# A change to a kernel

A Trainium2 kernel in raw Bass. Each change is traced through the code before it is run; then its result is given, and at the end why.

## The inputs

From the reference program:

~~~python
D_MODEL = 1024
BATCH = 1
SEQ = 2048
DEPTH = 1
RW_HEADS = 8
RW_HEAD_DIM = 64
RW_WIDTH = RW_HEADS * RW_HEAD_DIM
DECAY_LORA = 64
AAA_LORA = 64
GATE_LORA = 128
GN_EPS = 64e-5
NSA_HEADS = 8
NSA_KV_HEADS = 2
NSA_HEAD_DIM = 64
NSA_WIDTH = NSA_HEADS * NSA_HEAD_DIM
NSA_KV_WIDTH = NSA_KV_HEADS * NSA_HEAD_DIM
CMP_BLOCK = 32
CMP_STRIDE = 16
SEL_BLOCK = 64
N_SELECT = 8
WINDOW = 512
Q_BLOCK = 128
N_NSA_BRANCH = 3
FORCE_SCORE = 1e6
NEG_INF = -1e30
N_GROUPS = 4
EXPERTS_PER_GROUP = 8
N_EXPERTS = N_GROUPS * EXPERTS_PER_GROUP
TOP_K = 2
D_EXPERT = 512
ROW_BLOCK = 128
PLE_DIM = 256
NORM_EPS = 1e-6
RW_SIZES = (RW_WIDTH, RW_WIDTH, RW_WIDTH, DECAY_LORA, AAA_LORA, GATE_LORA)
REST_SIZES = (NSA_WIDTH, NSA_KV_WIDTH, NSA_KV_WIDTH, NSA_KV_WIDTH, NSA_KV_WIDTH,
              NSA_KV_WIDTH, NSA_KV_WIDTH, N_NSA_BRANCH * NSA_HEADS, D_MODEL, D_MODEL)
RW_IN = 3 * RW_WIDTH + DECAY_LORA + AAA_LORA + GATE_LORA
kernel_name = 'hybrid_rwkv7_nsa_hiermoe_block'
~~~

The reference program's inputs, by name, type and shape:

~~~text
x: float32 [1, 2048, 1024]
p: float32 [1, 1, 2048, 256]
g_mix: float32 [1, 1024]
w_in: float32 [1, 1024, 5144]
mu_shift: float32 [1, 1792]
rw_w0: float32 [1, 512]
rw_w2: float32 [1, 64, 512]
rw_a0: float32 [1, 512]
rw_a2: float32 [1, 64, 512]
rw_g2: float32 [1, 128, 512]
rw_k_k: float32 [1, 512]
rw_k_a: float32 [1, 512]
rw_r_k: float32 [1, 8, 64]
rw_ln_w: float32 [1, 512]
rw_ln_b: float32 [1, 512]
cmp_pos_k: float32 [1, 32, 64]
cmp_pos_v: float32 [1, 32, 64]
cmp_k_w1: float32 [1, 2048, 64]
cmp_k_w2: float32 [1, 64, 64]
cmp_v_w1: float32 [1, 2048, 64]
cmp_v_w2: float32 [1, 64, 64]
nsa_gate_b: float32 [1, 24]
w_up_rwkv: float32 [1, 512, 1024]
w_up_nsa: float32 [1, 512, 1024]
w_out: float32 [1, 1024, 1024]
g_ffn: float32 [1, 1024]
w_group: float32 [1, 1024, 4]
b_group: float32 [1, 4]
w_router: float32 [1, 1024, 32]
b_router: float32 [1, 32]
w_exp_gate_up: float32 [1, 32, 1024, 1024]
w_exp_down: float32 [1, 32, 512, 1024]
w_ple_proj: float32 [1, 256, 1024]
g_ple_norm: float32 [1, 1024]
g_ple_gate_in: float32 [1, 1024]
w_ple_gate: float32 [1, 1024, 1024]
g_final: float32 [1024]
~~~

## The kernel

This version passes the check below. Parts that the changes do not touch are left out, as marked.

~~~python
from contextlib import ExitStack
import math
import numpy as np
import concourse.bass as bass
from concourse import mybir
F32 = mybir.dt.float32
F32R = mybir.dt.float32r
I32 = mybir.dt.int32
ALU = mybir.AluOpType
ACT = mybir.ActivationFunctionType
AX = mybir.AxisListType
P = 128
D = 1024
S = 2048
DC = D // P
NT = S // P
# ... lines 17 to 23 left out
NSA_HEADS, KV_HEADS = 8, 2
Q_PER_KV = NSA_HEADS // KV_HEADS
# ... lines 26 to 33 left out
SLOPES = [2.0 ** (-8.0 * (h + 1) / NSA_HEADS) for h in range(NSA_HEADS)]
# ... lines 35 to 40 left out
class Chain:
# ... lines 42 to 53 left out
        self.before, self.per = self.n, per
        self.base, self.n = i * per + self.n, 0
    def end(self, trips):
        assert self.n == self.per, (self.n, self.per)
        self.base, self.n = 0, self.before + trips * self.per
class Stage:
# ... lines 60 to 63 left out
    def ps(self, name, shape, dt=F32):
        return self.ctx.enter_context(self.nc.psum_tensor(f"{self.name}_{name}", shape, dt))
# ... lines 66 to 97 left out
def build_identity(pool, ident, seen):
    pool.memset(ident[:, :], 0.0).then_inc(seen, 1)
# ... lines 100 to 102 left out
CH = P
# ... lines 104 to 116 left out
class Fill:
    def __init__(self):
# ... lines 119 to 126 left out
        self.at = {job: n for n, job in enumerate(self.jobs)}
        for n, job in enumerate(self.jobs):
            table = self.turn_no if job[0] == "turn" else self.tile_no
# ... lines 130 to 140 left out
        at = self.first[lead]
# ... lines 142 to 145 left out
        for upto, goal in ((SLOTS * (QCH - 1) - 4, self.first[self.at[("cols", 1, N_RW)]]),
# ... lines 147 to 149 left out
            n, begin, done = upto - done, at, upto
            for s in range(n):
                end = begin + (goal - begin) * (s + 1) // n
# ... lines 153 to 163 left out
def stage_front(nc, A, Z, x_t, early):
    H = RW_HEADS
    F = Fill()
# ... lines 167 to 170 left out
    with ExitStack() as ctx:
        st = Stage(nc, ctx, "fr")
# ... lines 173 to 207 left out
        ident = st.sb("ident", [P, P])
# ... lines 209 to 238 left out
        flat = lambda t: t.rearrange("p h t -> p (h t)")
# ... lines 240 to 245 left out
        def width(j):
            return N_GATE if j == GATE_TILE else P
# ... lines 248 to 263 left out
        def _(sync):
            def load_w(m):
# ... lines 266 to 271 left out
                sync.dma_start(w_raw[:, m % 2, :, 0:width(j)], W[:, :, col:col + width(j)]).then_inc(w_in[m % 2], 16)
# ... lines 273 to 289 left out
            def ended(n, kind, q, j):
# ... lines 291 to 295 left out
                sync.dma_start(rows[:, q * QT:(q + 1) * QT], zs[0:width(j), m % ZS, :]).then_inc(z_out[m % ZS], 16)
# ... lines 297 to 435 left out
        def _(pe):
# ... lines 437 to 479 left out
            def mean(c):
                pe.wait_ge(o_ok, c + 1)
                pe.matmul(cb[:, 0, :], average[:, :], flat(o[:, c % 2, :, :]), start=True, stop=True).then_inc(mean_made, 1)
# ... lines 483 to 551 left out
            def chunk(c):
# ... lines 553 to 653 left out
                for i in range(PAIRS):
                    dst = [eb[s * HD:(s + 1) * HD, 0, i * HD:(i + 1) * HD] for s in range(2)]
# ... lines 656 to 663 left out
                for i in range(PAIRS):
                    dst = [xb[s * HD:(s + 1) * HD, 0, i * CH:(i + 1) * CH] for s in range(2)]
# ... lines 666 to 692 left out
        def _(act):
            a = Chain(act, acted)
            def high(m):
# ... lines 696 to 701 left out
                act.copy(w_h[:, m % 2, :, 0:cols_].bitcast(F32R), w_raw[:, m % 2, :, 0:cols_]).then_inc(wh_ok, 1)
            def square(q, t):
# ... lines 704 to 706 left out
                act.activation(junk[:, :], x_t[:, t, :], ACT.Square, accum_out=stat[:, 0, t:t + 1]).then_inc(squares, 1)
# ... lines 708 to 710 left out
            def ended(n, kind, q, j):
                act.wait_ge(filled, n + 1)
                if kind == "turn":
                    t, h = j // 2, j % 2
                    if q:
                        act.copy(x_t[:, t, 4 * h * P:4 * (h + 1) * P], fb[:, n % 2, :]).then_inc(turn_kept, 1)
                        return
                    act.copy(hT_h[:, 4 * h:4 * h + 4, t * P:(t + 1) * P].bitcast(F32R), by4(fb[:, n % 2, :])).then_inc(turn_h, 1)
# ... lines 719 to 722 left out
                if ROW_Q <= j * P < ROW_Q + NSA_W:
                    act.activation(zs[:, m % ZS, :], fb[:, n % 2, :], ACT.Copy, scale=q_scale[:, j - ROW_Q // P:j - ROW_Q // P + 1]).then_inc(tile_out, 1)
                else:
                    act.copy(zs[0:width(j), m % ZS, :], fb[0:width(j), n % 2, :]).then_inc(tile_out, 1)
# ... lines 727 to 732 left out
            def split(q, c):
# ... lines 734 to 739 left out
                act.copy(hT_h[:, c, :].rearrange("p (a t) -> p a t", a=QCH).bitcast(F32R), x_t[:, :, c * P:(c + 1) * P]).then_inc(split_h, 1)
# ... lines 741 to 745 left out
            def center_square(c):
# ... lines 747 to 749 left out
                act.activation(flat(tt[:, :, :]), flat(o[:, c % 2, :, :]), ACT.Square).then_inc(sqo_ok, 1)
            def decays(c):
# ... lines 752 to 760 left out
                for i in range(PAIRS):
                    ins = act.activation(aa[:, i, :], cb[:, 1, i * P:(i + 1) * P], ACT.Sigmoid, bias=par[:, A0, i:i + 1])
# ... lines 763 to 766 left out
                act.activation(flat(sq[:, :, :]), flat(kk[:, :, :]), ACT.Square).then_inc(sq_ok, 1)
            def gate(c):
# ... lines 769 to 771 left out
                act.copy(flat(go[:, c % 2, :, :]), cb[:, 0, :]).then_inc(go_ok, 1)
            def norm_roots(c, post):
# ... lines 774 to 779 left out
                if post >= 0:
                    ins = act.activation(nv[:, 1, :], cb[:, 1, CH:2 * CH], ACT.Sqrt, bias=eps[:, 0:1], scale=1.0 / HD)
                ins.then_inc(nv_ok, 1)
            def exps(c):
# ... lines 784 to 787 left out
                act.activation(flat(e2[:, :, :]), flat(cm[:, :, :]), ACT.Exp, scale=DECAY_SCALE)
                act.activation(flat(cm[:, :, :]), flat(cm[:, :, :]), ACT.Exp, scale=-DECAY_SCALE)
                act.activation(flat(el[:, :, :]), flat(sg[:, :, :]), ACT.Exp, scale=-DECAY_SCALE)
                if c >= 2:
                    act.wait_ge(s_ok, c)
                act.activation(dec[:, c % 2, :, :], dec_t[:, :, :], ACT.Exp, scale=-DECAY_SCALE).then_inc(ex_ok, 1)
# ... lines 794 to 814 left out
            def chunk(c):
# ... lines 816 to 818 left out
                for n, src in enumerate((xb[:, 0, :], xb[:, 1, :], eb[:, 0, :])):
                    act.wait_ge(turned, 3 * c + n + 1)
                    act.copy(flat(tok[:, n, :, :]), src).then_inc(tok_ok, 1)
# ... lines 822 to 833 left out
                for i, at in ((0, 0), (2, 0), (1, B32)):
                    act.copy(C64[quad(i), :, at:at + B32], by32(eb[quad(i), 1, 0:H * B32])).then_inc(c1_ok, 1)
# ... lines 836 to 839 left out
                for i in (1, 3):
                    act.copy(X2[quad(i), :, :], by32(xb[quad(i), 1, 0:H * B32])).then_inc(x2_ok, 1)
                slot()
                act.wait_ge(i2_made, c + 1)
                act.copy(C64[quad(1), :, 0:B32], by32(eb[quad(1), 1, 0:H * B32])).then_inc(c2_ok, 1)
# ... lines 845 to 849 left out
                act.copy(X3[half(1), :, :], by64(xb[half(1), 1, :])).then_inc(x3_ok, 1)
                slot()
                act.wait_ge(w_made, c + 1)
                act.copy(flat(Wt[:, :, :]), cb[:, 1, :]).then_inc(wt_ok, 1)
# ... lines 854 to 861 left out
                act.copy(flat(o[:, k, :, :]), xb[:, 0, :]).then_inc(o_ok, 1)
# ... lines 863 to 870 left out
            act.activation(nv[:, 1, :], cb[:, 1, CH:2 * CH], ACT.Sqrt, bias=eps[:, 0:1], scale=1.0 / HD).then_inc(nv_ok, 1)
        @block.vector
        def _(dve):
            v = Chain(dve, vec)
            wide = lambda t, n: t.rearrange("p (i o) -> p i o", o=1).to_broadcast([t.shape[0], t.shape[1], n])
            per = lambda n: wide(par[:, n, :], CH)
            def low(m):
# ... lines 878 to 880 left out
                cols_ = width(F.jobs[tile_at[m]][2])
# ... lines 882 to 920 left out
            def shift_2(c):
                v.link(dve.tensor_tensor(sh[:, :, :], sh[:, :, :], wide(mu[:, :], CH), ALU.mult))
# ... lines 923 to 927 left out
            def center(c):
                dve.wait_ge(mean_made, c + 1)
                dve.tensor_tensor(flat(o[:, c % 2, :, :]), flat(o[:, c % 2, :, :]), cb[:, 0, :], ALU.subtract).then_inc(cen_ok, 1)
            def cumulate(c):
                dve.wait_ge(lw_ok, c + 1)
                v.link(dve.tensor_tensor_scan(flat(cum[:, :, :]), flat(reset[:, :, :]), flat(sg[:, :, :]), 0.0, ALU.mult, ALU.add))
# ... lines 934 to 981 left out
            def bonus_out(c):
                dve.wait_ge(rk_made, c + 1)
                v.link(dve.tensor_tensor(flat(bonus[:, c % 2, :, :]), cb[:, 0, :], flat(sh[:, 8:12, :]), ALU.mult))
# ... lines 985 to 1045 left out
            def chunk(c):
# ... lines 1047 to 1051 left out
                for s in range(2):
                    own = slice(s * HD, (s + 1) * HD)
                    ins = dve.tensor_tensor(mid[own, :, own], state[own, :, :], wide(dec[own, k, 0, :], HD), ALU.mult)
# ... lines 1055 to 1077 left out
                dve.transpose(flat(D2[:, 1, :, :]), flat(D2[:, 0, :, :])).then_inc(d1_ok, 1)
# ... lines 1079 to 1112 left out
                dve.tensor_copy(flat(U[:, :, :]), cb[:, 0, :]).then_inc(u_ok, 1)
# ... lines 1114 to 1125 left out
                dve.tensor_tensor(state[:, :, :], state[:, :, :], wide(dec[:, k, 1, :], HD), ALU.mult).then_inc(s_ok, 1)
# ... lines 1127 to 1139 left out
            scale_keys(NCH + 1, NCH - 1)
            affine(NCH - 1)
            add_bonus(NCH - 1)
            gated(NCH - 1)
CMP_BLOCK, CMP_STRIDE, SEL_BLOCK, N_SELECT, WINDOW = 32, 16, 64, 8, 512
N_CMP = (S - CMP_BLOCK) // CMP_STRIDE + 1
N_SEL = S // SEL_BLOCK
# ... lines 1147 to 1152 stand in the diff
            "act": {"exp": 2.1, "exps": -8.15, "turn_p": -3.05, "out": -0.1, "back": 2.25, "turn_y": 5.25, "take": 1.95},
            "dve": {"mask": 0.1, "scores": -10.1, "inverse": -8.1, "select": 0.25, "totals": 1.2},
            "pool": {"normalise": -3.6, "add_heads": -2.9, "open": -0.15, "choose": 2.35, "bias": -2.7, "add": 2.7, "take_q": -0.05}}
    SHORT = {"pe": {"weigh": 2.35, "score": 0.7, "scores": -9.55, "turn_p": -4.3, "out": -0.65, "back": 2.3, "turn_y": 5.4},
             "act": {"exp": 1.7, "exps": -8.6, "turn_p": -4.35, "out": -0.55, "back": 2.4, "turn_y": 5.65, "take": 2.5},
             "dve": {"mask": 0.2, "scores": -10.05, "inverse": -8.5, "select": 2.4, "totals": -0.6},
             "pool": {"normalise": -7.35, "add_heads": -2.8, "open": -0.05, "choose": 3.85, "bias": -1.45, "add": 2.2, "take_q": 1.4}}
    SPREAD = {"first_from": 0, "first_to": -0.1, "second_from": -0.1, "second_to": 3.4, "local_from": 2.8, "local_to": -0.25, "short_local_from": -0.2, "short_local_share": 0.57, "short_after": 1.1, "short_before": 2.25}
    def __init__(self):
# ... lines 1162 to 1164 left out
        for n, (t, g) in enumerate(pairs):
# ... lines 1166 to 1168 left out
        self.at = {unit: u for u, unit in enumerate(self.units)}
        self.first, self.block = [], []
        for u, (t, g, b) in enumerate(self.units):
            self.first.append(len(self.block))
            if self.in_halves(u):
                for heads in ((0, 1), (2, 3)):
                    self.block += [(u, heads, tuple(range(kb, min(kb + 2, t + 1)))) for kb in range(0, t + 1, 2)]
            else:
                self.block += [(u, tuple(range(Q_PER_KV)), (kb,)) for kb in range(self.low(u), t + 1)]
        self.n = len(self.block)
        self.first.append(self.n)
        f = self.first
        self.small = self.at[WINDOW // P + 1, KV_HEADS - 1, SEL] + 1
        self.runs_at, self.run_end, self.begin, self.last = {}, [], [], []
        total = 0
# ... lines 1184 to 1193 stand in the diff
                    begin = max(begin, step if part else self.last[u - 1])
                for i, (h, at, wide) in enumerate(runs):
                    step = max(begin + i * max(end - begin, 1) / len(runs), self.taken(u, h, at, wide) - 1)
                    assert step < self.needed(u, h)
                    self.runs_at.setdefault(step, []).append((total, u, h, at, wide, at + wide == width))
                    if i == part == 0:
                        self.begin.append(step)
                    total += 1
            self.last.append(step)
            self.run_end.append(total)
        self.out_step = [0] * len(pairs)
        later = self.n + 2 * self.FRONTS_APART
        for n in reversed(range(len(pairs))):
            t, g = pairs[n]
            u = self.at[t, g, SEL]
            later = min(self.begin[u] - (self.TABLE_STEPS if self.reused(u) else 7 if t else 6), later - self.FRONTS_APART)
# ... lines 1210 to 1212 left out
        cut = f[self.at[RUN // P - 1, 0, WIN]]
# ... lines 1214 to 1224 left out
        for n, (t, g) in enumerate(pairs):
# ... lines 1226 to 1236 left out
            put(max(self.begin[self.at[t, g, SEL]], out + 6), "bias", t, g, engines=("pool",))
            if g == 0 and t + 2 < NT:
                put(self.last[self.at[t + 2, 1, SEL]], "take_q", t, 0, engines=("pool",))
        for u, (t, g, b) in enumerate(self.units):
            put(f[u + 1], "back", t, 2 * g + b, engines=("pe", "act"))
            put(f[u + 1], "add", t, 2 * g + b, engines=("pool",))
            put(self.needed(u, Q_PER_KV - 1), "totals", t, 2 * g + b, engines=("dve",))
# ... lines 1244 to 1246 left out
        for step in sorted(self.runs_at):
# ... lines 1248 to 1257 left out
        for before, after in zip(pairs, pairs[1:]):
# ... lines 1259 to 1266 left out
    def y_home(self, t):
        return t % self.Y_RING if t >= RUN // P else (1, 4, 3, 2, 0, 1, 4, 3)[t]
# ... lines 1269 to 1271 left out
    def width(self, u):
        return (self.units[u][0] + 1 - self.low(u)) * P
    def home(self, u):
# ... lines 1275 to 1277 left out
        return 1 if b == SEL else 0, RUN * (u // 2 % 2) if b == SEL and t < RUN // P else 0
    def in_halves(self, u):
        t, _, b = self.units[u]
        return b == SEL and t >= RUN // P
    def half(self, u):
        return (self.units[u][0] + 2) // 2
    def needed(self, u, h):
        return self.first[u] + (h // 2 * self.half(u) if self.in_halves(u) else 0)
    def taken(self, u, h, at, wide):
        side, column = self.home(u)
        need = 0
        for v in range(u):
            other, start = self.home(v)
            end = min(column + at + wide, start + self.width(v))
            if other == side and max(column + at, start) < end:
                blocks = (end - start + P - 1) // P
                need = max(need, self.needed(v, h) + ((blocks + 1) // 2 if self.in_halves(v) else blocks))
        return need
    def table_free(self, u):
        column, ends = self.home(u)[1], [0]
        for v in range(u):
            start = self.home(v)[1]
            if self.units[v][2] == SEL and max(column, start) < min(column + self.width(u), start + self.width(v)):
                ends.append(self.run_end[v])
        return max(ends)
    def reused(self, u):
        return 4 <= u < len(self.units) and self.in_halves(u)
# ... lines 1305 to 1311 left out
    def place_of_runs(self, u):
# ... lines 1313 to 1320 left out
        if self.in_halves(u - 1):
            return f[u - 1] + spread["local_from"], f[u - 1] + self.half(u - 1) + spread["local_to"]
        if u > self.at[RUN // P, KV_HEADS - 1, SEL]:
# ... lines 1324 to 1329 left out
def stage_nsa(nc, A, Z, shared, early):
    G, R = KV_HEADS, Q_PER_KV
    outer = ExitStack()
    with outer:
        kp = Stage(nc, outer, "at")
        k_hi, k_lo = (kp.sb(n, [P, 2, G, S]) for n in ("k_hi", "k_lo"))
# ... lines 1336 to 1339 left out
        ident = kp.sb("ident", [P, P])
        KINDS = ((ROW_KW, ROW_VW), (ROW_KS, ROW_VS))
        F = Plan()
        WK = WINDOW + P
# ... lines 1344 to 1349 left out
        qf = take(QF * R * P).rearrange("p (k h t) -> p k h t", k=QF, h=R)
        t_cmp, keep_t, force_t = take(256), take(64), take(64)
        t_win, rows_ok = kp.sb("t_win", [P, WK]), kp.sb("rows_ok", [P, 1])
        overlap, pair = kp.sb("overlap", [P, N_SEL]), kp.sb("pair", [P, HD])
        q_raw = kp.sb("q_raw", [P, G, R, P])
        q_s = kp.sb("q_s", [P, 2, G, R, P])
        q_in, q_high, q_ok = (kp.lasting_sem(n, Z["whole"]) for n in ("q_in", "q_high", "q_ok"))
        qf_in = [kp.lasting_sem(f"qf_in{k}", Z["whole"]) for k in range(QF)]
        def q_rows(t, g):
            return Z["z"][ROW_Q + g * R * HD:ROW_Q + (g + 1) * R * HD, :].rearrange("(h d) s -> d h s", d=HD)[:, :, t * P:(t + 1) * P]
# ... lines 1360 to 1368 left out
        def split_q(pool, o):
# ... lines 1370 to 1374 left out
            pool.tensor_copy(whole(q_s, every).bitcast(F32R), raw(every)).then_inc(q_high, 1)
            pool.wait_ge(q_high, o + 1)
            pool.tensor_tensor(whole(q_s, rest).bitcast(F32R), raw(rest), whole(q_s, rest), ALU.subtract).then_inc(q_ok, 1)
            pool.wait_ge(q_ok, o + 1)
        with ExitStack() as ctx:
# ... lines 1380 to 1392 left out
            acc = st.ps("acc", [P, 2, 512])
            out = st.ps("out", [P, 512])
            tp = st.ps("tp", [P, 4, 512])
            gp = st.ps("gp", [P, NT * N_GATE])
# ... lines 1397 to 1432 left out
            def _(pool):
                build_identity(pool, ident, id_ok)
# ... lines 1435 to 1443 left out
                step(pool.iota(t_win[:, :], [[1, WK]], base=-WINDOW, channel_multiplier=-1, allow_small_or_imprecise_dtypes=True))
                masked(t_win[:, :], [[-1, WK]], WINDOW, 1, NEG)
                masked(t_win[:, :], [[1, WK]], -1, -1, NEG)
# ... lines 1447 to 1469 left out
            def _(pe):
                def turn_v(n):
# ... lines 1472 to 1474 left out
                    for t in range(4):
                        ins = pe.transpose(tp[:, n % 4, t * P:(t + 1) * P],
                                           v_raw[:, n // 4, (n % 4 * 4 + t) * P:(n % 4 * 4 + t + 1) * P], ident[:, :])
# ... lines 1478 to 1506 left out
                for t in range(NT):
                    ins = pe.transpose(gp[:, t * N_GATE:(t + 1) * N_GATE], g_raw[:, t * P:(t + 1) * P],
                                       ident[0:N_GATE, 0:N_GATE])
                ins.then_inc(g_made, 1)
            @block.scalar
            def _(act):
                def high(i):
                    br, g = i // G, i % G
                    act.wait_ge(in_k[i], 32)
                    act.copy(k_hi[:, br, g, :].bitcast(F32R), key_rows(i)).then_inc(k_high, 1)
# ... lines 1517 to 1522 left out
                for a in range(2):
                    act.copy(pos_p[:, a:a + 1], out[0:HD, POS + a:POS + a + 1]).then_inc(pos_ok, 1)
                def hidden(a):
                    act.wait_ge(hid_made, a + 1)
                    act.wait_ge(pos_ok, a + 1)
                    for g in range(G):
                        act.activation(hid[:, a, g, :], acc[0:HD, a, g * P:g * P + N_CMP], ACT.Gelu_apprx_tanh,
                                       bias=pos_p[:, a:a + 1]).then_inc(hid_ok, 1)
                def values(n):
                    act.wait_ge(turned, n + 1)
                    act.copy(v2[:, n // 4, n % 4 * 4:n % 4 * 4 + 4, :, 0:HD].bitcast(F32R),
# ... lines 1534 to 1548 left out
            def _(dve):
                def low(i):
                    br, g = i // G, i % G
                    dve.wait_ge(k_high, i + 1)
                    dve.tensor_tensor(k_lo[:, br, g, :].bitcast(F32R), key_rows(i), k_hi[:, br, g, :], ALU.subtract).then_inc(k_ok, 1)
# ... lines 1554 to 1575 left out
        with ExitStack() as ctx:
            st = Stage(nc, ctx, "aq")
            pc, pct = st.sb("pc", [P, R, P]), st.sb("pct", [P, R, P])
            cst = st.sb("cst", [P, 3, R])
            imp, heads_sum = st.sb("imp", [P, N_SEL]), st.sb("heads_sum", [P, P])
            SELS = 6
            sel = st.sb("sel", [P, SELS, N_SEL])
            top = st.sb("top", [P, 8])
            tg = st.sb("tg", [P, S])
            sc_even, sc_odd = st.sb("sc_even", [P, R, WK]), st.sb("sc_odd", [P, R, S])
            UR = 8
            least, total = st.sb("least", [P, UR, 2, R]), st.sb("total", [P, UR, R])
            weight = st.sb("weight", [P, R])
            PT = 3
# ... lines 1590 to 1596 stand in the diff
                st.sem(n) for n in ("s_made", "s_read", "exp_ok", "turned", "hi_ok", "lo_ok", "pv_made", "ot_ok"))
            misc_made, misc_read, cexp_ok, inv_ok, pc_ok, imp_ok, sel_ok, tg_ok, y_ok, vec = (
                st.sem(n) for n in ("misc_made", "misc_read", "cexp_ok", "inv_ok", "pc_ok", "imp_ok", "sel_ok",
                                    "tg_ok", "y_ok", "vec"))
            added, picked, opened, tot_ok, pool_vec = (st.sem(n) for n in ("added", "picked", "opened", "tot_ok", "pool_vec"))
            y_homes = [y[:, k, :, :, :] for k in range(Y)] + [
                t_sel[:, k * NSA_W:(k + 1) * NSA_W].rearrange("p (g h d) -> p g h d", g=G, h=R) for k in range(2)]
            y_of = lambda t: y_homes[F.y_home(t)]
            room_o = pct[:, :, :].rearrange("p h t -> p (h t)")[:, 0:R * HD + N_SEL]
            room_b = oT[:, :, :].rearrange("p h t -> p (h t)")[:, 0:R * HD]
            by_head = lambda a: a[:, 0:R * HD].rearrange("p (h d) -> p h d", h=R)
            wide_heads = lambda a: a.rearrange("p (h o) -> p h o", o=1).to_broadcast([P, R, HD])
            gate_of = lambda t, g, b: gates[:, t, 3 * R * g:3 * R * (g + 1)].rearrange("p (h b) -> p b h", b=3)[:, b, :]
            y_out = st.lasting_sem("y_out", Z["whole"])
            block = st.block()
            flat = lambda a: a.rearrange("p h t -> p (h t)")
            order = lambda t: NT - 1 - t
            front_no = lambda t, g: G * order(t) + g
            def sc_of(u):
                side, column = F.home(u)
                return (sc_even, sc_odd)[side][:, :, column:column + F.width(u)]
# ... lines 1618 to 1625 left out
            def _(pool):
# ... lines 1627 to 1637 left out
                def normalise(t, g):
                    f = front_no(t, g)
                    pool.wait_ge(inv_ok, f + 1)
                    pool.tensor_tensor(pc[:, :, 0:N_CMP], pc[:, :, 0:N_CMP],
                                       cst[:, 2, :].rearrange("p (h o) -> p h o", o=1).to_broadcast([P, R, N_CMP]),
                                       ALU.mult).then_inc(pc_ok, 1)
                def add_heads(t, g):
# ... lines 1645 to 1648 left out
                    for h in range(2, R):
                        pool.wait_ge(added, (R - 1) * f + h - 1)
                        pool.tensor_tensor(total_p, total_p, pct[0:N_CMP, h, :], ALU.add).then_inc(added, 1)
                pv = Chain(pool, pool_vec)
                def open_y(t, g):
# ... lines 1654 to 1657 left out
                    pv.link(pool.tensor_tensor(imp[:, :], room_o[:, R * HD:R * HD + N_SEL], keep_t[:, at], ALU.mult))
# ... lines 1659 to 1667 left out
                def choose(t, g):
# ... lines 1669 to 1672 left out
                    pool.tensor_scalar(sel[:, f % SELS, :], imp[:, :], HIGHEST, NEG, ALU.is_lt, ALU.mult).then_inc(sel_ok, 1)
                def add(t, j):
# ... lines 1675 to 1677 left out
                    pv.link(pool.tensor_tensor(weight[:, :], total[:, u % UR, :], gate_of(t, g, 1 if b == SEL else 2), ALU.mult))
# ... lines 1679 to 1685 left out
                def bias(t, g):
# ... lines 1687 to 1691 left out
                    if F.table_free(u):
                        pool.wait_ge(s_read, F.table_free(u))
# ... lines 1694 to 1700 left out
                for kind, t, g in F.pool:
# ... lines 1702 to 1711 left out
                    if kind == "bias":
                        bias(t, g)
# ... lines 1714 to 1716 left out
            def _(pe):
                def misc_free(n):
                    pe.wait_ge(misc_read, n)
                def event(kind, t, k):
                    n = F.misc[kind, t, k]
                    if kind == "scores":
# ... lines 1723 to 1725 left out
                        for h in range(R):
                            ins = pe.matmul(misc[:, h * P:h * P + N_CMP], qf[own, order(t) % QF, h, :], kcmp[own, 0:N_CMP], start=True, stop=True)
                    if kind == "turn_p":
                        pe.wait_ge(pc_ok, front_no(t, k) + 1)
                        misc_free(n)
                        for h in range(R):
                            ins = pe.transpose(misc[0:N_CMP, h * P:(h + 1) * P], pc[:, h, 0:N_CMP], ident[:, :])
                    if kind == "out":
                        misc_free(n)
                        pe.wait_ge(added, (R - 1) * (front_no(t, k) + 1))
                        pe.matmul(misc[:, R * HD:R * HD + N_SEL], heads_sum[0:N_CMP, :], overlap[0:N_CMP, :], start=True, stop=True)
                        for h in range(R):
                            ins = pe.matmul(misc[:, h * HD:(h + 1) * HD], pct[0:N_CMP, h, :], vcmp[0:N_CMP, k, :], start=True, stop=True)
                    if kind == "back":
                        pe.wait_ge(ot_ok, F.at[t, k // 2, k % 2] + 1)
                        misc_free(n)
                        for h in range(R):
                            ins = pe.matmul(misc[:, h * HD:(h + 1) * HD], oT[:, h, :], pair[:, :], start=True, stop=True)
                    if kind == "turn_y":
                        pe.wait_ge(y_ok, F.at[t, G - 1, SEL] + 1)
                        misc_free(n)
                        for c in range(NSA_W // P):
                            ins = pe.transpose(misc[:, c * P:(c + 1) * P], y_of(t)[:, c // 2, 2 * (c % 2):2 * (c % 2) + 2, :]
                                               .rearrange("p h d -> p (h d)"), ident[:, :])
                    ins.then_inc(misc_made, 1)
                def turn(n):
# ... lines 1752 to 1775 stand in the diff
                    t, g, b = F.units[u]
                    pe.wait_ge(lo_ok, n + 1)
                    if n == F.first[u] and u:
                        pe.wait_ge(ot_ok, u)
                    wide = len(heads) * P
                    for j, kb in enumerate(kbs):
                        for p in (p_hi, p_lo):
                            ins = pe.matmul(o_bank[:, heads[0] * P:heads[0] * P + wide], v2[:, b, kb, g, :].bitcast(F32R),
                                            flat(p[:, n % PT, :, :])[:, j * wide:(j + 1) * wide].bitcast(F32R),
                                            start=kb == F.low(u) and p is p_hi, stop=kb == t and p is p_lo)
# ... lines 1786 to 1796 left out
            def _(act):
                def event(kind, t, k):
                    f = front_no(t, k)
                    n = F.misc.get((kind, t, k))
                    if kind == "exps":
                        act.wait_ge(misc_read, F.misc["scores", t, k] + 1)
                        for h in range(R):
                            ins = act.activation(pc[:, h, 0:N_CMP], pc[:, h, 0:N_CMP], ACT.Exp, scale=-1.0,
                                                 bias=cst[:, 0, h:h + 1], accum_out=cst[:, 1, h:h + 1])
                        ins.then_inc(cexp_ok, 1)
                    if kind == "turn_p":
# ... lines 1808 to 1810 left out
                        act.copy(flat(pct[0:N_CMP, :, :]), misc[0:N_CMP, :]).then_inc(misc_read, 1)
                    if kind == "out":
                        act.wait_ge(misc_made, n + 1)
                        act.copy(room_o, misc[:, 0:R * HD + N_SEL]).then_inc(misc_read, 1)
                    if kind == "back":
                        act.wait_ge(misc_made, n + 1)
                        act.copy(room_b, misc[:, 0:R * HD]).then_inc(misc_read, 1)
                    if kind == "turn_y":
                        act.wait_ge(misc_made, n + 1)
                        if order(t):
                            act.wait_ge(y_out, 16 * order(t))
                        act.copy(flat(yT[:, :, :]), misc[:, :]).then_inc(misc_read, 1)
                        act.wait_ge(misc_read, n + 1)
                        act.dma_start(Z["yn"].rearrange("(c p) s -> p c s", p=P)[:, :, t * P:(t + 1) * P],
                                      yT[:, :, :]).then_inc(y_out, 16)
                def exp(i, u, h, at, wide):
# ... lines 1827 to 1839 stand in the diff
                        act.wait_ge(y_ok, u)
                    act.copy(flat(oT[:, :, :]), o_bank[:, :]).then_inc(ot_ok, 1)
                for kind, *what in F.act:
                    if kind == "hi":
                        high(*what)
                    elif kind == "exp":
                        exp(*what)
                    elif kind == "take":
# ... lines 1848 to 1852 left out
            def _(dve):
                v = Chain(dve, vec)
                def compressed_scores(n, t, g):
                    dve.wait_ge(misc_made, n + 1)
                    for h in range(R):
                        ins = dve.tensor_tensor_reduce(
                            out=pc[:, h, 0:N_CMP], in0=misc[:, h * P:h * P + N_CMP],
                            in1=t_cmp[:, P - t * (P // CMP_STRIDE):P - t * (P // CMP_STRIDE) + N_CMP],
                            scale=-SLOPES[g * R + h], scalar=HIGHEST, op0=ALU.add, op1=ALU.min, accum_out=cst[:, 0, h:h + 1])
# ... lines 1862 to 1869 left out
                def select(t, g):
                    dve.wait_ge(imp_ok, front_no(t, g) + 1)
                    v.link(dve.max(top[:, :], imp[:, :]))
                    dve.match_replace(imp[:, :], top[:, :], imp[:, :], HIGHEST).then_inc(picked, 1)
                def totals(t, j):
                    u = F.at[t, j // 2, j % 2]
                    dve.wait_ge(exp_ok, R * (u + 1))
                    dve.reciprocal(total[:, u % UR, :], total[:, u % UR, :]).then_inc(tot_ok, 1)
# ... lines 1878 to 1884 left out
                        select(t, k)
                    if kind == "totals":
                        totals(t, k)
                def mask(i, u, h, at, wide):
                    t, g, b = F.units[u]
                    dve.wait_ge(s_made, i + 1)
                    if b == SEL:
                        dve.wait_ge(tg_ok, front_no(t, g) + 1)
# ... lines 1893 to 1911 stand in the diff
                        low(*what)
                    elif kind == "mask":
                        mask(*what)
                    else:
                        event(kind, *what)
N_GROUPS, PER_GROUP = 4, 8
N_EXPERTS = N_GROUPS * PER_GROUP
# ... lines 1919 to 1922 left out
def stage_mix(nc, A, Z, keep):
    lg = keep["lg"]
    with ExitStack() as ctx:
        st = Stage(nc, ctx, "mx")
# ... lines 1927 to 1941 left out
        ident, stat = st.sb("ident", [P, P]), st.sb("stat", [P, 2, 4])
        ups, outs = st.ps("ups", [P, 2, 2, TW]), st.ps("outs", [P, TB, 2, 512])
        tp, lps = st.ps("tp", [P, 512]), st.ps("lps", [P, 512])
# ... lines 1945 to 2026 left out
        def _(pool):
            build_identity(pool, ident, id_ok)
# ... lines 2029 to 2038 left out
        def _(pe):
# ... lines 2040 to 2065 left out
            def turn(m, half):
                pe.wait_ge(xn_ok, m + 1)
                pe.wait_ge(ht_ok, 2 * m + half)
                for c in range(HALF):
                    ins = pe.transpose(tp[:, c * P:(c + 1) * P], xn[:, (half * HALF + c) * P:(half * HALF + c + 1) * P], ident[:, :])
# ... lines 2071 to 2105 left out
        def _(act):
            def up_highs(d):
                act.wait_ge(w_in[d % RAW], 32 * (d // RAW + 1))
                act.copy(up_h[:, :, :, column(d)].bitcast(F32R), up_slot(d)).then_inc(up_high, 1)
            def wo_highs(c):
                act.wait_ge(w_in[c % RAW], 32 * (DC // RAW) + 16 * (c // RAW + 1))
                act.copy(wo_h[:, c, :].bitcast(F32R), slots[c % RAW]).then_inc(wo_high, 1)
# ... lines 2113 to 2115 left out
            def square(m):
# ... lines 2117 to 2119 left out
                act.activation(xn[:, :], res[:, m % TB, :], ACT.Square, accum_out=stat[:, m % 2, 0:1]).then_inc(squares, 1)
# ... lines 2121 to 2123 left out
            def take_turned(m, half):
                act.wait_ge(turned, 2 * m + half + 1)
                act.wait_ge(l_made, m)
                act.copy(hT[:, half * HALF:(half + 1) * HALF, :].rearrange("p c t -> p (c t)"), tp[:, :]).then_inc(ht_ok, 1)
# ... lines 2128 to 2156 left out
        def _(dve):
# ... lines 2158 to 2192 left out
            def scale(m):
# ... lines 2194 to 2203 left out
            for b in range(N_BLOCKS):
# ... lines 2205 to 2207 left out
                for d in range(DC):
# ... lines 2209 to 2211 left out
                    if b:
                        if d == 1:
                            mean(second)
                        if d == 2:
                            take_logits(first)
                            scale(second)
# ... lines 2218 to 2229 left out
                scale(tile(b, 0))
# ... lines 2231 to 2234 left out
            scale(second)
            take_logits(second)
            dve.wait_ge(l_ok, NT)
def stage_route(nc, A, Z, keep, wx):
# ... lines 2239 to 2241 left out
    with ExitStack() as ctx:
        st = Stage(nc, ctx, "rt")
        E3 = [P, N_EXPERTS, NT]
        small = lambda n: st.sb(n, [P, NT, 1])
        gmax, gsum, g_at, m1, m2, at, ratio, total = (small(n) for n in ("gmax", "gsum", "g_at", "m1", "m2", "at", "ratio", "total"))
# ... lines 2247 to 2255 left out
        ident = wx["ident"]
# ... lines 2257 to 2261 left out
        pos, sums, listed = st.ps("pos", [P, 512]), st.ps("sums", [P, 512]), st.ps("listed", [P, 512])
# ... lines 2263 to 2274 left out
        def _(pool):
# ... lines 2276 to 2288 left out
            build_identity(pool, ident, id_ok)
# ... lines 2290 to 2295 left out
        def _(pe):
            pe.wait_ge(init, 6)
            pe.wait_ge(hots_ok, 1)
            flat = both[:, :, :].rearrange("p e t -> p (e t)")
            pe.matmul(sums[:, :], ones_m[:, :], flat, start=True, stop=True).then_inc(made, 1)
            pe.matmul(pos[:, :], behind[:, :], flat, start=True, stop=True).then_inc(made, 1)
# ... lines 2302 to 2309 left out
        def _(act):
# ... lines 2311 to 2315 left out
            for h in range(2):
                half = slice(h * DC // 2, (h + 1) * DC // 2)
                act.copy(gate_w[:, 0, half, :].bitcast(F32R), raw[:, 0, :].rearrange("p (c n) -> p c n", c=DC)[:, half, :]).then_inc(high_ok, 1)
        @block.vector
        def _(dve):
# ... lines 2321 to 2323 left out
            wide = lambda t, n: t.to_broadcast([P, NT, n])
# ... lines 2325 to 2332 left out
            groups = lg[:, :, 0:N_GROUPS]
# ... lines 2334 to 2365 left out
            flat = lambda t: t[:, :, :].rearrange("p e t -> p (e t)")
# ... lines 2367 to 2409 left out
def stage_experts(nc, A, Z, keep, wx, last):
    ends = keep["ends"]
    with ExitStack() as ctx:
        st = Stage(nc, ctx, "ex")
# ... lines 2414 to 2426 left out
        ident = wx["ident"]
# ... lines 2428 to 2556 left out
        def _(act):
            def high(i, k, p):
                act.wait_ge(raw_in[p], (2 * i + k + 1) * 16)
                for h in range(2):
                    half = slice(h * PART // 2, (h + 1) * PART // 2)
                    act.copy(part(p, k)[0][:, half].bitcast(F32R), raw[:, p, half]).then_inc(high_ok, 1)
            def x_high(b):
                act.copy(xT[:, 0, :, :].rearrange("p (b c) t -> p b (c t)", b=2).bitcast(F32R), tp[:, :, :]).then_inc(xh_ok, 1)
            def store_before(b):
                act.wait_ge(y_made, b + 1)
                act.wait_ge(y_out, b * 16)
                act.copy(y[:, :].rearrange("p (n c) -> p n c", n=2), yps[:, :, :]).then_inc(y_ok, 1)
                act.wait_ge(y_ok, b + 1)
                act.dma_start(Z["rows"][bass.ds(b * P, P), :], y[:, :]).then_inc(y_out, 16)
            def expert(i, k, after):
                def one(b, is_last):
# ... lines 2573 to 2585 left out
                    act.copy(hidT[:, 0, :, :].rearrange("p c t -> p (c t)").bitcast(F32R), tph[:, :]).then_inc(hh_ok, 1)
# ... lines 2587 to 2638 left out
def final_weights(last):
    flat = last["raw"][:, :, :].rearrange("p k n -> p (k n)")
# ... lines 2641 to 2644 left out
        st = Stage(nc, ctx, "mo")
# ... lines 2646 to 2660 left out
def stage_final(nc, A, Z, keep, last):
    out_row, weight = keep["out_row"], keep["weight"]
    with ExitStack() as ctx:
        st = Stage(nc, ctx, "fi")
# ... lines 2665 to 2679 left out
        total, mean, root, inv = (st.sb(n, [P, 2, 3]) for n in ("total", "mean", "root", "inv"))
        ident, warm = st.sb("ident", [P, P]), st.sb("warm", [P, 2])
# ... lines 2682 to 2790 left out
        def _(act):
            n_squares = [0]
            def square(src, dst, k, which, done):
                if n_squares[0]:
                    act.wait_ge(squares, n_squares[0])
                act.activation(dst, src, ACT.Square, accum_out=total[:, k, which:which + 1]).then_inc(squares, 1)
# ... lines 2797 to 2799 left out
            def high(c):
                if c < 0:
                    act.wait_ge(raw_in[2], 64)
                    act.copy(w_ph[:, :, :].bitcast(F32R), proj_raw).then_inc(wh_ok, 1)
                    return
                act.wait_ge(raw_in[c // (DC // 2)], 16)
                act.activation(w_gh[:, c, :].bitcast(F32R), gate_raw[:, c, :], ACT.Copy, scale=g_in[:, c:c + 1]).then_inc(wh_ok, 1)
# ... lines 2807 to 2814 left out
            def p_high(t):
# ... lines 2816 to 2818 left out
                act.copy(pT_h[:, :, :].rearrange("p c t -> p (c t)").bitcast(F32R), pps[:, 0:PLE]).then_inc(pth_ok, 1)
# ... lines 2820 to 2825 left out
            for t in SLOTS_:
# ... lines 2827 to 2834 left out
                if has(t + 1):
# ... lines 2836 to 2838 left out
                    act.copy(xT_h[:, (t + 1) % 2, :, :].rearrange("p (b c) t -> p b (c t)", b=2).bitcast(F32R), tp[:, :, :]).then_inc(xth_ok, 1)
# ... lines 2840 to 2848 left out
                if has(t + 2):
# ... lines 2850 to 2852 left out
                    act.activation(xn[:, :], x[:, (t + 2) % XB, :], ACT.Copy, scale=inv[:, k, MIX:MIX + 1]).then_inc(xn_ok, 1)
# ... lines 2854 to 2856 left out
        def _(dve):
# ... lines 2858 to 2865 left out
            dve.memset(total[:, :, :], 1.0).then_inc(clear, 1)
# ... lines 2867 to 2877 left out
            for t in SLOTS_:
# ... lines 2879 to 2915 left out
                dve.tensor_scalar(mean[:, k, :], total[:, k, :], 1.0 / D, NORM_EPS, ALU.mult, ALU.add).then_inc(mean_ok, 1)
# ... lines 2917 to 2966 left out
~~~

## The check

Each version is built for the chip and then run in the instruction-level simulator with its race detector on. The run must end, and the outputs must be finite and agree with the reference within bounds. A version can fail by a data race, a semaphore race, a deadlock, NaN or inf, wrong values, a read of memory that it has not written, or a refusal by the build. The simulator fills memory that was never written with NaN and refuses most reads of bytes that still belong to an earlier tile.

## Change 1, to the kernel above

~~~diff
--- before.py
+++ after.py
@@ -1147,6 +1147,7 @@
 HIGHEST = 3e38
 WIN, SEL = 0, 1
 RUN = 1024
+WIDE = 512
 class Plan:
     Y_RING, FRONTS_APART, TABLE_STEPS = 3, 7, 8
     LONG = {"pe": {"weigh": 2.35, "score": 0.3, "scores": -10.05, "turn_p": -3.25, "out": -0.25, "back": 2.45, "turn_y": 5.95},
@@ -1184,10 +1185,10 @@
         for u in range(len(self.units)):
             width, halves = self.width(u), self.in_halves(u)
             if halves:
-                runs = [(h, at, min(RUN, width - at)) for h in range(Q_PER_KV) for at in range(0, width, RUN)]
+                runs = [(h, at, min(WIDE, width - at)) for h in range(Q_PER_KV) for at in range(0, width, WIDE)]
                 groups = [runs[:len(runs) // 2], runs[len(runs) // 2:]]
             else:
-                groups = [[(h, at, min(RUN, width - at)) for at in range(0, width, RUN) for h in range(Q_PER_KV)]]
+                groups = [[(h, at, min(WIDE, width - at)) for h in range(Q_PER_KV) for at in range(0, width, WIDE)]]
             for part, runs in enumerate(groups):
                 begin, end = self.place_of_half(u, part) if halves else self.place_of_runs(u)
                 if u:
@@ -1590,7 +1591,7 @@
             p_hi, p_lo = st.sb("p_hi", [P, PT, R, P]), st.sb("p_lo", [P, PT, R, P])
             oT = st.sb("oT", [P, R, P])
             y, yT = st.sb("y", [P, Y, G, R, HD]), st.sb("yT", [P, NSA_W // P, P])
-            s_bank, t_bank = st.ps("s_bank", [P, 2, RUN]), st.ps("t_bank", [P, 2, 512])
+            s_bank, t_bank = st.ps("s_bank", [P, 3, WIDE]), st.ps("t_bank", [P, 3, 512])
             o_bank, misc = st.ps("o_bank", [P, 512]), st.ps("misc", [P, 512])
             tabs = st.sem("tabs")
             s_made, s_read, exp_ok, turned, hi_ok, lo_ok, pv_made, ot_ok = (
@@ -1752,24 +1753,21 @@
                     u, heads, kbs = F.block[n]
                     if n == F.needed(u, heads[0]):
                         pe.wait_ge(exp_ok, R * u + heads[-1] + 1)
-                    if n >= 2:
-                        pe.wait_ge(lo_ok, n - 1)
+                    if n >= 3:
+                        pe.wait_ge(lo_ok, n - 2)
                     for i, (kb, h) in enumerate((kb, h) for kb in kbs for h in heads):
                         at = (kb - F.low(u)) * P
-                        ins = pe.transpose(t_bank[:, n % 2, i * P:(i + 1) * P], sc_of(u)[:, h, at:at + P], ident[:, :])
+                        ins = pe.transpose(t_bank[:, n % 3, i * P:(i + 1) * P], sc_of(u)[:, h, at:at + P], ident[:, :])
                     ins.then_inc(turned, 1)
                 def score(i, u, h, at, wide):
                     t, g, b = F.units[u]
                     pe.wait_ge(q_ok, order(t) + 1)
-                    if i >= 2:
-                        pe.wait_ge(s_read, i - 1)
+                    if i >= 3:
+                        pe.wait_ge(s_read, i - 2)
                     key = F.low(u) * P + at
-                    for c in range(0, wide, 512):
-                        size = min(512, wide - c)
-                        dst = s_bank[:, i % 2, c:c + size]
-                        for n, k in enumerate((k_hi, k_lo)):
-                            ins = pe.matmul(dst, q_s[:, t % 2, g, h, :].bitcast(F32R),
-                                            k[:, b, g, key + c:key + c + size].bitcast(F32R), start=n == 0, stop=n == 1)
+                    for n, k in enumerate((k_hi, k_lo)):
+                        ins = pe.matmul(s_bank[:, i % 3, 0:wide], q_s[:, t % 2, g, h, :].bitcast(F32R),
+                                        k[:, b, g, key:key + wide].bitcast(F32R), start=n == 0, stop=n == 1)
                     ins.then_inc(s_made, 1)
                 def weigh(n):
                     u, heads, kbs = F.block[n]
@@ -1827,13 +1825,13 @@
                     act.wait_ge(s_read, i + 1)
                     sc, size = sc_of(u), at + wide
                     act.activation(sc[:, h, 0:size], sc[:, h, 0:size], ACT.Exp, scale=-1.0,
-                                   bias=least[:, u % UR, 1 if at else 0, h:h + 1], accum_out=total[:, u % UR, h:h + 1]).then_inc(exp_ok, 1)
+                                   bias=least[:, u % UR, at // WIDE % 2, h:h + 1], accum_out=total[:, u % UR, h:h + 1]).then_inc(exp_ok, 1)
                 def high(n):
                     act.wait_ge(turned, n + 1)
                     if n >= PT:
                         act.wait_ge(pv_made, n - PT + 1)
                     own = slice(0, F.columns(n))
-                    act.copy(flat(p_hi[:, n % PT, :, :])[:, own].bitcast(F32R), t_bank[:, n % 2, own]).then_inc(hi_ok, 1)
+                    act.copy(flat(p_hi[:, n % PT, :, :])[:, own].bitcast(F32R), t_bank[:, n % 3, own]).then_inc(hi_ok, 1)
                 def take_out(u):
                     act.wait_ge(pv_made, F.first[u + 1])
                     if u:
@@ -1893,19 +1891,20 @@
                         column = F.home(u)[1] + at
                         table = tg[:, column:column + wide]
                     else:
-                        table = t_win[:, WK - wide:WK]
+                        start = WK - F.width(u) + at
+                        table = t_win[:, start:start + wide]
                     if F.taken(u, h, at, wide):
                         dve.wait_ge(turned, F.taken(u, h, at, wide))
-                    slot = least[:, u % UR, 1 if at else 0, h:h + 1]
+                    slot = least[:, u % UR, at // WIDE % 2, h:h + 1]
                     if at:
-                        dve.wait_ge(s_read, i if F.in_halves(u) else i - R + 1)
-                    dve.tensor_tensor_reduce(out=sc_of(u)[:, h, at:at + wide], in0=s_bank[:, i % 2, 0:wide], in1=table,
-                                             scale=-SLOPES[g * R + h], scalar=least[:, u % UR, 0, h:h + 1] if at else HIGHEST,
+                        dve.wait_ge(s_read, i)
+                    dve.tensor_tensor_reduce(out=sc_of(u)[:, h, at:at + wide], in0=s_bank[:, i % 3, 0:wide], in1=table,
+                                             scale=-SLOPES[g * R + h], scalar=least[:, u % UR, (at // WIDE + 1) % 2, h:h + 1] if at else HIGHEST,
                                              op0=ALU.add, op1=ALU.min, accum_out=slot).then_inc(s_read, 1)
                 def low(n):
                     dve.wait_ge(hi_ok, n + 1)
                     own = slice(0, F.columns(n))
-                    dve.tensor_tensor(flat(p_lo[:, n % PT, :, :])[:, own].bitcast(F32R), t_bank[:, n % 2, own],
+                    dve.tensor_tensor(flat(p_lo[:, n % PT, :, :])[:, own].bitcast(F32R), t_bank[:, n % 3, own],
                                       flat(p_hi[:, n % PT, :, :])[:, own], ALU.subtract).then_inc(lo_ok, 1)
                 for kind, *what in F.dve:
                     if kind == "lo":
~~~

### Trace

1. Hunks in order.
- Constant `WIDE = 512` added; `RUN` stays 1024.
- `Plan.__init__`: run lists cut at 512 columns; unsplit units change from `at` outer to `h` outer.
- PSUM: `s_bank` from [P, 2, 1024] to [P, 3, 512], `t_bank` from [P, 2, 512] to [P, 3, 512].
- `turn`: slot `n % 3`, wait `lo_ok >= n - 2`.
- `score`: slot `i % 3`, wait `s_read >= i - 2`, one two-matmul group.
- `exp`: bias slot of `least` becomes `at // WIDE % 2`.
- `high`: `t_bank[:, n % 3]`.
- `mask`: new `t_win` start, alternating `least` slots, wait `s_read >= i`.
- `low`: `t_bank[:, n % 3]`.

2. PSUM space. Old: `s_bank` 2*1024*4 = 8192 bytes, `t_bank` 4096, `o_bank` 2048, `misc` 2048, in all 16384. New: `s_bank` 3*512*4 = 6144, `t_bank` 6144, plus 2048 and 2048, again 16384 bytes, which is exactly 8 banks of 2 KiB. The setup pools `acc`, `out`, `tp`, `gp` belong to an earlier `ExitStack`, whose `with` closes before `st = Stage(nc, ctx, "aq")`. Each slot of the two rings is one whole bank.

3. Run lists. Split units have t >= 8, widths 1152 to 2048. At width 1152 the pieces are 512, 512, 128; at 2048 there are four of 512. All four heads give 12 or 16 runs, and half is 6 or 8, so the cut falls between heads 1 and 2 as `needed(u, h)` requires. A window unit of width 640 gives pieces (0, 512), (512, 128) per head. Width 128 stays one piece. The last-piece flag `at + wide == width` is true once per head, in head order 0..3, so an exp per flagged run keeps `exp_ok` counting in the order of `R * u + heads[-1] + 1`. The line that turns the flag into an exp is left out.

4. Score ring. Runs 0, 1, 2 write banks 0, 1, 2 without waiting. Run 3 writes bank 0 after `s_read >= 1`, meaning mask 0 has finished reading it. Run 10 writes bank 1 after `s_read >= 8`, meaning masks 0..7, and bank 1's previous tenant is run 7. `s_read` is raised only by the mask instruction in the printed DVE code, one per run, in run order. No two engines meet in one bank: mask i first waits `s_made >= i + 1`, raised by the second matmul, and the Trainium skill's PSUM page says matmuls land in issue order.

5. Matmul shapes: `wide` is at most 512, within the one-bank limit. The group begins with `start=n == 0` on `k_hi` and adds `k_lo`; no other group is open in that bank. Key range is `F.low(u) * P + at` for `wide` columns: for the final piece at 1536, 1536..2048 of S = 2048. In bounds.

6. Turn ring. Turn 3 takes bank 0 after `lo_ok >= 1`; low 0 itself waited `hi_ok >= 1`, so both ACT and DVE reads of bank 0 are over. For turn 20: bank 2, `lo_ok >= 18`, low 17 read bank 17 % 3 = 2. `high` and `low` index with the same modulus. The ACT read and the DVE read of one bank are ordered by `dve.wait_ge(hi_ok, n + 1)`. `p_hi`/`p_lo` keep PT = 3 and the `pv_made` wait in `high`. No printed user of `t_bank` retains `% 2`.

7. Running minimum, four pieces with runs i..i+3. Piece 0: scalar `HIGHEST`, result to slot 0. Piece 512: scalar slot (1+1)%2 = 0, result slot 1. Piece 1024: scalar slot 1, result slot 0. Piece 1536: scalar slot 0, result slot 1. Could a scalar be read stale? The Vector page warns that a same-engine read after write needs a semaphore; `dve.wait_ge(s_read, i)` at run i means runs 0..i-1 have completed, and run i-1 is the same head's previous piece, because `h` is now outer in both lists. The overwrite of slot 0 by the third piece is covered by the same wait. The old `i - R + 1` would suit only the old order, and it is gone.

8. Exp. Given the final piece, `at // WIDE % 2` equals the slot that piece wrote: 1536 gives 1, 1024 gives 0, 512 gives 1, 0 gives 0. `s_read >= i + 1` covers every earlier piece, so `sc[:, h, 0:size]` is all written. Reuse of `least[u % UR]` occurs eight units later; `totals` on the DVE waits `exp_ok >= R * (u + 1)`, and its place `needed(u, 3)` plus at most 1.2 lies well before the runs of unit u + 8.

9. Window table. With WK = 640 and width 640: start 0, columns 0..512, then start 512, columns 512..640. With width 256: start 384, columns 384..640, the old slice. Values line up with the key columns.

10. Score storage reuse. `taken` takes `at` and `wide` and counts v's blocks up to the end of the overlap. Example: v split with 2048 columns and a new piece at 512..1024: end 1024, 8 blocks, `needed(v, h) + 4` pair-blocks, exactly those containing columns below 1024. A finer piece therefore waits for fewer turns but for all that read its bytes. `wait_ge(turned, ...)` closes it. The `tg` table stays guarded by `table_free`, whose `run_end` counts runs through `total`, the same unit as `s_read`.

11. Does the planned order still fit? `step < self.needed(u, h)` is asserted. The last run of a group that gets more than four runs moves from 3/4 of its interval to 5/6 or 7/8, still short of `end` when begin precedes end by at least 1 and `taken - 1` does not bind. With `first_to` -0.1 and a five-block window unit, if the interval spans that unit the last step is near f[u] - 0.7, still early. Where the max with `last[u - 1]` leaves less than 1 step before `end`, the fallback spreads over 1 step, moving the last run by at most 0.125 from `begin`. The body of `place_of_half` and most of that of `place_of_runs` are left out, so the margin cannot be computed in full.

12. Deadlock through queue order. Score i waits for mask i-3, whose step is no later; mask i-3 waits for `turned >= taken`, and its step is at least `taken - 1`, with score placed 0.3 later, behind that turn. Turn n waits for low n-3, a looser bound than before. Exp sits 1.7 or 2.1 steps after its run, and the turn that needs it must not be awaited by a `hi` ahead of it; old runs at f[u] - 1.4 would already put exp past f[u], so the left-out lines 1248 to 1257 must place it with some further bound. Later run steps are a risk there, not a shown fault.

13. Weighing. Data order, banks, bounds and minima all close on printed lines. The riskiest new access is the third piece's overwrite of slot 0 with a scalar from slot 1, closed by `dve.wait_ge(s_read, i)`. The remaining risk is an untuned plan: a failed assert at build, or an ordering cycle. The forecast is a pass.

Verdict before the run: it passes the check (chance of passing: 72 in 100).

### Result

The version deadlocked.

~~~text
DeadlockException: Deadlock detected!
simulate(): machine quiescent with 16 timeline(s) still parked — deadlock:
  Core 0: PE waits for DVE, DVE waits for PE.
  The program has branches, so an instruction said to be still to come may never run.
  Core 0: PE is stuck at I-18597 (Matmult, kernel.py:1769): aq_s_read (Sem232) is 9 and must be >= 10. DVE I-41282 (ISA, kernel.py:1901) would add 1, but come
~~~

## Trying a fix

The message, cut after "but come", leaves PE at `score` 12, whose `s_read >= i - 2` asks 10, with nine masks done. The change puts `h` outside `at` in unsplit units, while `step` takes `taken - 1` alone, so steps can fall. Likely run 8 opens a second window unit over unit 0's five-block storage: its 512-wide pieces need four turns, its 128-wide ones five. Then `sorted(runs_at)` issues 8, 10, 12 before 9. Mask 10 waits `s_made >= 11`, but scores 0 to 8 and 10 make ten; PE, at 12, waits for a tenth mask. A repair must keep issue order equal to numbering. Carrying the previous step forward does so for split and unsplit lists alike and keeps the `h`-outer order that `s_read >= i` rests on.

~~~diff
--- before.py
+++ after.py
@@ -1195,5 +1195,5 @@
                     begin = max(begin, step if part else self.last[u - 1])
                 for i, (h, at, wide) in enumerate(runs):
-                    step = max(begin + i * max(end - begin, 1) / len(runs), self.taken(u, h, at, wide) - 1)
+                    step = max(step if i else begin, begin + i * max(end - begin, 1) / len(runs), self.taken(u, h, at, wide) - 1)
                     assert step < self.needed(u, h)
                     self.runs_at.setdefault(step, []).append((total, u, h, at, wide, at + wide == width))
~~~

Steps can no longer fall within a group, and `begin` already carries them between groups and units, so scores and masks run in number order. The assert should hold: a raised step equals an earlier one of its group, whose heads share one `needed`. No memory count changes. Raised runs may delay an exp, yet the window's five-turn bound also held before the change. A second ordering fault in the left-out placement remains possible, but a pass is likelier. Chance of passing: 77 in 100.

The patched version passed the check.

The pass bears out that falling steps caused the deadlock, since the patch moves a step only where it would fall. It does not show which unit held run 8, since the try's "Likely" guesses at left-out lines. The cut message does not show which wait held the DVE, so `s_made >= 11` is inferred. The patched version was not run on a chip. The patch cures the fault and keeps the change whole. It gives up placing a later head's piece at its own lower floor within a group of runs.

## Why change 1 failed

The deciding rule comes from the code: waits that count by run number require issue in run number order, and a sort by `step` gives that order only where `step` never falls along the numbering.

Before the change an unsplit unit had one piece per head, at most 1024 wide, so `taken` never fell from one head to the next. A chip would hang too: the Trainium skill's PSUM page makes VectorE's queue strict FIFO, and the PE program holds the same wait.

The trace in hindsight. Step 4 went wrong: "`s_read` is raised only by the mask instruction in the printed DVE code, one per run, in run order." Run order was assumed. Step 3 checked only list order, step 7 built "runs 0..i-1 have completed" on it, and step 12's "mask i-3, whose step is no later" is false for the same reason. Step 8's "`s_read >= i + 1` covers every earlier piece" and step 13's "closed by `dve.wait_ge(s_read, i)`" rest on the same assumption and fall with it. So does step 13's "Data order, banks, bounds and minima all close on printed lines".

Step 10 worked out that `taken` depends on the piece, and step 11 examined `step` only against `needed`. Neither asked whether it could fall from one run to the next. Printed code showed the danger: `self.runs_at.setdefault(step, [])`, `sorted(self.runs_at)` and the `max` with `taken - 1`. Two successive 640-wide units on one side give floors 3, 4, 3, 4 for the later unit's first runs when the earlier one is unit 0.

Step 13 named an "ordering cycle" as a general risk without deriving it. The patched version makes the assumption of step 4 true. The space, bank and table sums of steps 2, 5 and 9 hold.

To carry over. When a change reorders or splits numbered work that is issued by a sorted plan step, check that the step never falls along the numbering, because waits such as `s_read >= i - 2` and `s_made >= i + 1` count on issue in number order.
